# A change to a kernel

A Trainium2 kernel in raw Bass. Each change is traced through the code before it is run; then its result is given, and at the end why.

## The inputs

From the reference program:

~~~python
D_MODEL = 1024
BATCH = 1
SEQ = 512
DEPTH = 1
DEC_BATCH = 8
DEC_SEQ = 4
PAST_LEN = 4096
PAGE_SIZE = 128
HEAD_DIM = 64
NSA_HEADS = 8
NSA_KV_GROUPS = 2
NSA_REP = NSA_HEADS // NSA_KV_GROUPS
NSA_N_BRANCH = 3
CMP_BLOCK = 32
CMP_STRIDE = 16
CMP_SPAN = CMP_BLOCK // CMP_STRIDE
CMP_HIDDEN = 128
SEL_BLOCK = 64
N_SEL = 16
NSA_WINDOW = 512
BLOCKS_PER_PAGE = PAGE_SIZE // SEL_BLOCK
DIL_CONFIGS = ((128, 1), (512, 4), (2048, 16))
N_DIL_GROUPS = 3
DIL_HEADS = 8
SGU_CHUNK = 128
SGU_GROUPS = 8
SGU_WIDTH = SGU_GROUPS * HEAD_DIM
D_FF = 4 * D_MODEL
N_BRANCHES = 3
NSA_Q_W = NSA_HEADS * HEAD_DIM
NSA_KV_W = NSA_KV_GROUPS * HEAD_DIM
DIL_W = DIL_HEADS * HEAD_DIM
COL_SPLITS = (NSA_Q_W, 2 * NSA_N_BRANCH * NSA_KV_W, NSA_N_BRANCH * NSA_HEADS, 3 * N_DIL_GROUPS * DIL_W, 2 * SGU_WIDTH, N_BRANCHES * D_MODEL)
D_IN = sum(COL_SPLITS)
SPLIT_POINTS = tuple(int(c) for c in np.cumsum(COL_SPLITS)[:-1])
BLOCK_Q = 128
SEL_Q_BLOCK = 32
FORCED_SCORE = 1e4
RMS_EPS = 1e-6
~~~

The reference program's inputs, by name, type and shape:

~~~text
x_prompt: float32 [1, 512, 1024]
x_sample: float32 [8, 4, 1024]
cache_cmp_kv: float32 [320, 1, 128, 2, 2, 64]
cache_sel_kv: float32 [320, 1, 128, 2, 2, 64]
cache_win_kv: float32 [8, 1, 512, 2, 2, 64]
cache_dil1_kv: float32 [8, 1, 128, 2, 8, 64]
cache_dil2_kv: float32 [8, 1, 512, 2, 8, 64]
cache_dil3_kv: float32 [8, 1, 2048, 2, 8, 64]
page_table: int32 [8, 32]
norm_mix_g: float32 [1, 1024]
w_in: float32 [1, 1024, 10008]
cmp_pe: float32 [1, 2, 32, 64]
cmp_w1: float32 [1, 2, 2048, 128]
cmp_b1: float32 [1, 2, 128]
cmp_w2: float32 [1, 2, 128, 64]
sgu_ln_g: float32 [1, 512]
sgu_ln_b: float32 [1, 512]
sgu_w: float32 [1, 8, 128, 128]
sgu_b: float32 [1, 8, 128]
w_branch_a: float32 [1, 512, 1024]
w_branch_b: float32 [1, 512, 1024]
w_branch_c: float32 [1, 512, 1024]
w_out: float32 [1, 1024, 1024]
norm_mlp_g: float32 [1, 1024]
w_up: float32 [1, 1024, 4096]
w_down: float32 [1, 4096, 1024]
norm_final_g: float32 [1024]
~~~

## The kernel

This version passes the check below. Parts that the changes do not touch are left out, as marked.

~~~python
from contextlib import ExitStack
import numpy as np
import concourse.bass as bass
from concourse import mybir
F32 = mybir.dt.float32
I32 = mybir.dt.int32
ALU = mybir.AluOpType
ACT = mybir.ActivationFunctionType
AX = mybir.AxisListType
P = 128
D = 1024
KD = D // P
SEQ = 512
B = 8
S = 4
NS = B * S
NT = SEQ + NS
HT = NT // 2
# ... lines 19 to 22 left out
DH = 64
G = 2
R = 4
SCALE = DH ** -0.5
# ... lines 27 to 37 left out
GELU_C = 0.7978845608028654
GELU_A = 0.044715
RMS_EPS = 1e-6
LN_EPS = 1e-5
RING = 9
UNIT = KD * P
# ... lines 44 to 47 left out
C_EPS = C_ONE + P
# ... lines 49 to 67 left out
def shape_constants():
# ... lines 69 to 73 left out
    for at, d in ((C_MC, 1), (C_M4, 4), (C_M16, 16)):
# ... lines 75 to 85 left out
    at = np.arange(P)
# ... lines 87 to 108 left out
    r[:, R_SGU:R_SGU + NS] = (b[:, None] == (np.arange(NS) // S)[None, :]) & (
        s[:, None] <= (np.arange(NS) % S)[None, :])
    return c, r
U_V = 0
U_U = U_V + 4
# ... lines 114 to 120 stand in the diff
def weight_stream(w_in, w_a, w_b, w_c, w_out, w_up, w_down):
    w = np.zeros((N_UNITS, P, UNIT), np.float32)
    def cols(m, c):
        return m[:, c].reshape(-1, P, len(c)).transpose(1, 0, 2)
    def unit(u, m, c):
        w[u].reshape(P, KD, P)[:, :, :len(c)] = cols(m, c)
# ... lines 127 to 132 left out
    at = 1304 + 4608
# ... lines 134 to 136 left out
    for i in range(4):
        w[U_V + i] = v[:, 2 * i:2 * i + 2].reshape(P, UNIT)
    for p in range(4):
        for n in range(9):
            unit(U_DIL + 9 * p + n, w_in, 1304 + n * 512 + P * p + np.arange(P))
# ... lines 142 to 157 stand in the diff
        unit(U_UP + j, w_up, P * j + np.arange(P))
    for j in range(8):
        m = cols(w_down, P * j + np.arange(P))
# ... lines 161 to 184 left out
class Chain:
    def __init__(self, eng, sem):
        self.eng, self.sem, self.n, self.base, self.per = eng, sem, 0, 0, 0
    def on(self, eng):
        self.eng = eng
        return self
    def link(self, ins):
        self.n += 1
        ins.then_inc(self.sem, 1)
        self.wait()
    def count(self, ins):
        self.n += 1
        ins.then_inc(self.sem, 1)
    def wait(self):
        at = self.base + self.n
        hold(self.eng, self.sem, at)
    def enter(self, turn, per):
        self.start, self.per, self.base = self.n, per, turn * per
# ... lines 203 to 206 left out
        self.base = 0
MET = [None, 32]
def hold(eng, sem, value):
    if not isinstance(value, int):
        eng.wait_ge(*MET)
    eng.wait_ge(sem, value)
def trunk(nc, t):
    ctx = ExitStack()
    with ctx:
        def sb(name, shape, stack=ctx, dt=F32):
            return stack.enter_context(nc.sbuf_tensor(name, shape, dt))
        def sem(name):
            return ctx.enter_context(nc.semaphore(name))
        banks = [ctx.enter_context(nc.psum_tensor(f"bank{i}", [P, 512], F32)) for i in range(8)]
# ... lines 221 to 223 left out
        hT = sb("hT", [P, KD, NT])
        oaT = sb("oaT", [P, R, NT])
        obT = sb("obT", [P, 4, NT])
        ocT = sb("ocT", [P, 4, NT])
# ... lines 228 to 230 left out
        bgate = sb("bgate", [P, 2, 3])
        ident = con[:, C_ID:C_ID + P]
        ones = con[:, C_ONE:C_ONE + P]
# ... lines 234 to 240 stand in the diff
        def ring_slot(wr, u):
            return wr[:, u % RING, :]
        class Track:
            put = 0
        bulk = [("dil3", b) for b in range(B)] + [("dil2", b) for b in range(B)] \
            + [("dil1", b) for b in range(B)] + [("win", b) for b in range(B)]
        sent = {"n": 0}
        def bulk_copies(eng, n):
            for name, b in bulk[sent["n"]:sent["n"] + n]:
                src, dst = t["cache_" + name], t["new_" + name]
                w, c = src.shape[1], src.shape[2]
                n_el = (w - S) * c
                if sent["n"] and sent["n"] % 2 == 0:
                    eng.wait_ge(sm["bulk_done"], 16 * sent["n"])
# ... lines 255 to 262 left out
        def load_units(sp, wr, u0, n):
            for u in range(u0, u0 + n):
                if u >= RING:
                    sp.wait_ge(sm["w_used"], u - RING + 1)
                sp.dma_start(ring_slot(wr, u), t["w"][u]).then_inc(w_landed[u % RING], 16)
        def unit_landed(eng, u, turn=0, per=0):
# ... lines 269 to 280 left out
        xk = sb("xk", [P, KD * NT], pc)
        xT = xk[:, :].rearrange("p (k q) -> p k q", k=KD)
# ... lines 283 to 286 left out
        p1 = ExitStack()
# ... lines 288 to 339 left out
        def rms_act(act, ch, src, sqb, n, rstd, squares=True):
# ... lines 341 to 798 left out
        def att_dve(dve, ch, turn, base, widths, nsa, masks, gate=None):
# ... lines 800 to 871 left out
        s_xa = sem("chunk_joined")
# ... lines 873 to 1185 left out
        s_dr = sem("dil_tile_copied")
# ... lines 1187 to 1303 left out
        for gg in range(2):
# ... lines 1305 to 1308 left out
        for gg in range(2):
# ... lines 1310 to 1317 left out
        p4 = ExitStack()
# ... lines 1319 to 1325 left out
        imp = sb("imp", [P, NSEG + 1], p4)
        score = [sb(f"score{i}", [P, NB], p4) for i in range(2)]
        part = sb("part", [P, NB], p4)
        best = sb("best", [P, 8], p4)
# ... lines 1330 to 1335 stand in the diff
        LQ = GB * 3 * 136
        lq = [w1f[:, LQ * i:LQ * i + LQ].rearrange("p (j g c) -> p j g c", j=GB, g=3)
# ... lines 1338 to 1343 stand in the diff
        s_w = sem("window_scores_ready")
        s_wr = sem("window_scores_read")
        s_s = sem("sel_scores_ready")
        s_sr = sem("sel_scores_read")
        s_a = sem("cmp_scores_ready")
# ... lines 1349 to 1352 left out
        s_imr = sem("importance_read")
# ... lines 1354 to 1368 left out
        s_dp = sem("dil_probs_ready")
        s_dt = sem("dil_probsT_written")
        s_dc = sem("dil_probsT_read")
# ... lines 1372 to 1375 left out
        def quad_landed(eng, n):
            for who in range(2):
                got = sum(quad_shares(m)[who] for m in range(n % NQ, n + 1, NQ))
                if quad_shares(n)[who]:
                    eng.wait_ge(s_ql[n % NQ][who], 16 * got)
        def quad_read(eng, n):
            name, gg, c = QUADS[n]
            if name == "win_k":
                eng.wait_ge(s_w, gg + 1)
            elif name == "sel":
                eng.wait_ge(s_s, 8 * gg + c + 1)
            elif name == "sel_v":
                eng.wait_ge(s_e, 10 * gg + c + 1)
# ... lines 1389 to 1394 left out
        def load_quad(eng, engine, who, n):
# ... lines 1396 to 1413 left out
            if name == "win_k":
                src = t["win_k"][b].rearrange("j p n -> p j n")
            elif name == "win_v":
                src = t["win_v"][b].rearrange("j p c n -> p j (c n)")
            elif name == "dil_v":
                src = t["dil_v"][b, :, c, :].rearrange("j p n -> p j n")
            elif c == 0:
                src = t["dil_k0"][b].rearrange("j p n -> p j n")
            else:
                src = t["dil_k12"][b, (c - 1) // 2, (c - 1) % 2].rearrange("j p n -> p j n")
# ... lines 1424 to 1518 left out
        def sel_act(act, gg, c):
            act.wait_ge(s_s, 8 * gg + c + 1)
            act.activation(T[gg][:, 512 * c:512 * c + 512], banks[4 + c % 2][:, :],
                           ACT.Copy).then_inc(s_sr, 1)
# ... lines 1523 to 1543 left out
        def sel_exp_act(act, gg):
            act.wait_ge(s_sm, gg + 1)
            act.activation(T[gg][:, 0:T_NEW + S], T[gg][:, 0:T_NEW + S], ACT.Exp, scale=SCALE,
                           bias=mt[:, gg, 1:2], accum_out=dn[:, gg, 1:2])
            act.activation(T[gg][:, T_NEW + S:T_CMP], T[gg][:, T_NEW + S:T_CMP], ACT.Exp, scale=SCALE,
                           bias=mt[:, gg, 2:3], accum_out=dn[:, gg, 2:3]).then_inc(s_se, 1)
# ... lines 1550 to 1572 left out
        def dil_exp_act(act, gg):
            act.wait_ge(s_dm, gg + 1)
            act.activation(TD[gg][:, :], TD[gg][:, :], ACT.Exp, scale=SCALE, bias=md[:, gg:gg + 1],
                           accum_out=dd[:, gg:gg + 1]).then_inc(s_de, 1)
        def dil_probs_dve(dve, ch, gg):
            dve.wait_ge(s_de, gg + 1)
            ch.link(dve.reciprocal(dd[:, gg:gg + 1], dd[:, gg:gg + 1]))
            dve.tensor_scalar(TD[gg][:, :], TD[gg][:, :], dd[:, gg:gg + 1], None,
                              ALU.mult).then_inc(s_dp, 1)
# ... lines 1582 to 1587 left out
        def flip_pe(pe, gg, k):
            at = 10 * gg + k
            if k in (0, 8, 9):
                pe.wait_ge(s_sp, 3 * gg + (1, 2, 3)[(0, 8, 9).index(k)])
# ... lines 1592 to 1598 stand in the diff
                last = pe.transpose(banks[4 + at % 3][0:m, P * i:P * i + P], T[gg][:, c0:c0 + m], ident)
            last.then_inc(s_ft, 1)
        def flip_act(act, gg, k):
            at = 10 * gg + k
            act.wait_ge(s_ft, at + 1)
            if at >= 3:
                act.wait_ge(s_e, at - 2)
            bank, to = banks[4 + at % 3], pT[:, at % 3, :]
            if k < 9:
                act.activation(to, bank[:, :], ACT.Copy).then_inc(s_fc, 1)
                return
            for i, (c0, m) in enumerate(turns_of(k)):
                last = act.activation(to[0:m, P * i:P * i + P], bank[0:m, P * i:P * i + P], ACT.Copy)
            last.then_inc(s_fc, 1)
# ... lines 1613 to 1641 left out
        def spread_pe(pe, gg):
            pe.wait_ge(s_om, gg + 1)
            pe.wait_ge(s_dc, gg + 1)
            pe.matmul(banks[1][:, 0:64], om[:, :], row[:, R_SPR:R_SPR + 64], start=True,
                      stop=True).then_inc(s_os, 1)
        def spread_act(act, gg):
            act.wait_ge(s_os, gg + 1)
            act.activation(oaT[:, :, SEQ + 16 * gg:SEQ + 16 * gg + 16],
                           banks[1][:, 0:64].rearrange("p (r t) -> p r t", r=R),
                           ACT.Copy).then_inc(s_or, 1)
        def dil_flip_pe(pe, gg):
            pe.wait_ge(s_dp, gg + 1)
            pe.wait_ge(s_dsr, 2)
# ... lines 1655 to 1660 stand in the diff
                                    TD[gg][:, P * c:P * c + m], ident)
            last.then_inc(s_dt, 1)
        def dil_flip_act(act, gg):
            act.wait_ge(s_dt, gg + 1)
            if gg:
                act.wait_ge(s_dvv, 10 * gg)
            for n in range(2):
                act.activation(pTD[:, 512 * n:512 * n + 512], banks[n][:, :], ACT.Copy)
            act.activation(pTD[:, 1024:1152], banks[2][:, 0:P], ACT.Copy)
            act.activation(pTD[0:12, 1152:1280], banks[2][0:12, P:2 * P], ACT.Copy).then_inc(s_dc, 1)
        def dil_values_pe(pe, gg, c):
            if c == 0:
                pe.wait_ge(s_dc, gg + 1)
# ... lines 1674 to 1693 left out
        def dil_spread_pe(pe, gg):
            pe.wait_ge(s_dom, gg + 1)
            pe.wait_ge(s_dc, gg + 1)
# ... lines 1697 to 1699 left out
            last.then_inc(s_dos, 1)
        def dil_spread_act(act, gg):
            act.wait_ge(s_dos, gg + 1)
# ... lines 1703 to 1708 stand in the diff
            def _(sp):
                def load_new(gg):
                    for g in range(3):
# ... lines 1712 to 1726 left out
            @block.gpsimd
            def _(pool):
                for n in range(len(QUADS)):
# ... lines 1730 to 1761 stand in the diff
                ch.count(dve.memset(imp[:, :], 0.0))
                ch.link(dve.memset(qb[:, :, :], 0.0))
                for g in range(G):
# ... lines 1765 to 1801 left out
            def _(pe):
                pe.wait_ge(s_qb, 1)
                cmp_pe(pe)
# ... lines 1805 to 1813 stand in the diff
                    flip_pe(pe, gg, 0)
                    flip_pe(pe, gg, 1)
                    if gg:
                        spread_pe(pe, 0)
                        dil_spread_pe(pe, 0)
                    dil_flip_pe(pe, gg)
# ... lines 1820 to 1827 stand in the diff
        pc.close()
        FACTORS = {1: ("A11", "B11"), 2: ("A12", "B21"), 3: ("S4", "B22"), 4: ("A22", "T4"),
                   5: ("S1", "T1"), 6: ("S2", "T2"), 7: ("S3", "T3")}
        ORDER = (1, 2, 6, 7, 4, 5, 3)
        SEVEN = {2: 1, 6: 2, 7: 3, 4: 4, 5: 6, 3: 7}
        ELEVEN = {2: 2, 6: 3, 7: 4, 4: 8, 5: 10, 3: 11}
        p6 = ExitStack()
        x6 = sb("x6", [P, KD, NT], p6)
        wr7 = sb("wring7", [P, 6, UNIT], p6)
        ws = sb("wsum", [P, 2, 3, 512], p6)
        u7 = sb("u7", [P, 5, HT], p6)
        th = sb("th", [P, 3, 4 * HT], p6)
        acc = sb("acc", [P, NT], p6)
        sqt = sb("sqt", [P, 2, NT], p6)
# ... lines 1842 to 1877 stand in the diff
            if units == 2:
# ... lines 1879 to 1900 stand in the diff
             "T4": cols_of(tm[:, 2, :], 4)}
        def input_sum(dve, b, n):
            out, x, y = {"T1": ("T1", "T3", "B11"), "T2": ("T2", "B22", "T1"),
                         "T3": ("T3", "B22", "T3"), "T4": ("T4", "B21", "T2")}[n]
            return dve.tensor_tensor(b[out], b[x], b[y], ALU.subtract)
        def weight_sum(dve, w, n):
            out, x, y, op = (("S1", "S3", "A22", ALU.add), ("S2", "S1", "A11", ALU.subtract),
                             ("S3", "A11", "S3", ALU.subtract), ("S4", "A12", "S2", ALU.subtract))[n]
            return dve.tensor_tensor(w[out], w[x], w[y], op)
        def product(pe, bank, w, b, k_tiles, first, last):
            for k in range(k_tiles):
                mm = pe.matmul(bank, w[:, P * k:P * k + P], b[:, k, :], start=first and k == 0,
                               stop=last and k == k_tiles - 1)
            return mm
        def made6(eng, at, n):
            if n == 3:
                eng.wait_ge(s_bu, at + 1)
            else:
                eng.wait_ge(s_bm, 6 * at + ORDER.index(n) + 1)
        def sum_of_squares_pe(pe, hf, bank, added, ready, done):
            c = slice(HT * hf, HT * hf + HT)
            pe.wait_ge(*added)
            pe.wait_ge(*ready)
            for m, q in enumerate((acc[:, c], sqt[:, 0, c], sqt[:, 1, c])):
                mm = pe.matmul(bank, ones, q, start=m == 0, stop=m == 2)
            mm.then_inc(done, 1)
        def residual_dve(dve, x, p, p1, scale, s_done, base, made, kept, s_last):
            u2, u3 = u7[:, 0, :], u7[:, 1, :]
            def add(out, a):
                if scale == 1.0:
                    ins = dve.tensor_tensor(out, a, out, ALU.add)
                else:
                    ins = dve.scalar_tensor_tensor(out=out, in0=a, scalar=scale, in1=out,
                                                   op0=ALU.mult, op1=ALU.add)
                ins.then_inc(s_done, 1)
            def read(n):
                dve.wait_ge(s_done, base + n)
# ... lines 1938 to 1949 left out
            dve.tensor_tensor(u2, p[6], p1, ALU.add).then_inc(s_done, 1)
            made(7)
            read(3)
            dve.tensor_tensor(u3, p[7], u2, ALU.add).then_inc(s_done, 1)
# ... lines 1954 to 1977 left out
        def squares_act(act, jp, st):
            for k in (2 * jp, 2 * jp + 1):
                if k >= 3:
                    act.wait_ge(s_xa, 5 * st + k - 2)
                act.activation(acc[:, :] if k == 0 else sqt[:, k % 2, :], x6[:, k, :],
                               ACT.Square).then_inc(s_xs, 1)
        def squares_dve(dve, jp, st):
            for k in (2 * jp, 2 * jp + 1):
                dve.wait_ge(s_xs, 6 * st + k + 1)
                if k:
                    if k > 1:
                        dve.wait_ge(s_xa, 5 * st + k - 1)
                    dve.tensor_tensor(acc[:, :], acc[:, :], sqt[:, k % 2, :], ALU.add
                                      ).then_inc(s_xa, 1)
        def tiles_of_x(jp):
            return [[x6[:, 2 * jp + a, HT * b:HT * b + HT] for b in range(2)] for a in range(2)]
# ... lines 1994 to 2158 stand in the diff
        s_rd = sem("up_product_read")
        s_at = sem("activation_tile_ready")
        flat_h = hT[:, :, :].rearrange("p k q -> p (k q)")
# ... lines 2162 to 2169 left out
        TB = {}
        for g in range(4):
            for name in ("B11", "T3", "B21", "B22"):
                TB[g, name] = cols_of(homes.pop(0), 4)
        for g in range(3):
            for name in ("T1", "T2", "T4"):
# ... lines 2176 to 2182 stand in the diff
            return {"A11": a11, "A12": a12, "S3": a21, "A22": a22, "S1": s[:, 0, :], "S2": s[:, 1, :],
                    "S4": s[:, 2, :]}
        def pair_landed(eng, v):
            for x in range(U7 + 2 * v, U7 + 2 * v + 2):
# ... lines 2187 to 2202 left out
        with nc.Block() as block:
            @block.sync
            def _(sp):
# ... lines 2206 to 2209 left out
                for hf in range(2):
                    for m in range(2 if hf == 0 else 4):
                        n = 4 if hf == 0 else 2
                        sp.wait_ge(sm["h_ready"], 3 * KD + KD * hf + n * m + n)
# ... lines 2214 to 2217 left out
            def _(act):
                def root(n, hf, bank):
                    act.wait_ge(sm["ss_ready"], 2 * n + hf)
                    act.activation(rstd[:, HT * hf:HT * hf + HT], bank[:, 0:HT], ACT.Sqrt,
                                   scale=1.0 / D, bias=con[:, C_EPS:C_EPS + 1]
# ... lines 2223 to 2225 left out
                for n, at in enumerate(FIRST):
                    act.wait_ge(s_pr, n + 1) if n < 3 else act.wait_ge(s_u7, 1)
                    act.activation(u7[:, at, :], first_bank(at), ACT.Relu).then_inc(s_ar, 1)
# ... lines 2229 to 2244 left out
            def _(dve):
# ... lines 2246 to 2268 left out
                def tile_sums(i):
                    b = {n: TB[i // 4, n][:, i % 4, :]
                         for n in ("B11", "T3", "B21", "B22", "T1", "T2", "T4")}
                    for n in ("T1", "T2", "T3", "T4"):
                        ins = input_sum(dve, b, n)
# ... lines 2274 to 2339 left out
                for jp in range(4):
# ... lines 2341 to 2347 left out
                    def made(n):
                        if n == 3:
                            dve.wait_ge(s_u7, 16 + 4 * jp + 4)
                        else:
                            dve.wait_ge(s_dp, DP + 6 * jp + ORDER.index(n) + 1)
# ... lines 2353 to 2358 left out
            def _(pe):
                pair_landed(pe, 0)
                for hf in range(2):
                    for k in range(KD):
                        pe.wait_ge(sm["h_ready"], KD + KD * hf + k + 1)
                        for u in range(2):
                            mm = pe.matmul(first_bank(2 * u + hf), wr7[:, (U7 + u) % 6, P * k:P * k + P],
# ... lines 2366 to 2369 left out
                for i in range(1, 16):
                    w = weight_tiles(i)
                    pair_landed(pe, i)
                    for o, n in enumerate(ORDER):
# ... lines 2374 to 2382 left out
                        if n in (6, 7, 3):
                            pe.wait_ge(s_wt, WT + 4 * (i - 1) + {6: 2, 7: 3, 3: 4}[n])
# ... lines 2385 to 2389 left out
                for jp in range(4):
                    for g in range(4):
# ... lines 2392 to 2394 left out
                        for o, n in enumerate(ORDER):
                            if g == 0:
                                if o == 1:
                                    pe.wait_ge(s_ar, kept(15 + jp))
                                elif o == 0 and jp < 2:
                                    pe.wait_ge(s_rd, up_read(14 + jp, 7))
                                elif o == 0:
                                    pe.wait_ge(s_dr, DR + 11 * (jp - 2) + 11)
                                elif jp == 0:
                                    pe.wait_ge(s_rd, up_read(15, SEVEN[ORDER[o - 1]]))
                                else:
                                    pe.wait_ge(s_dr, DR + 11 * (jp - 1) + ELEVEN[ORDER[o - 1]])
                            if jp == 0 and o == 0:
                                pe.wait_ge(s_at, at_sums(4 * g + 3))
                            if n in (6, 7, 3):
                                pe.wait_ge(s_wt, WT + 4 * (v - 1) + {6: 2, 7: 3, 3: 4}[n])
                            a, b = FACTORS[n]
                            mm = product(pe, prod_bank7(16 + jp, n), w[a], TB[g, b], 4, g == 0,
                                         g == 3)
                            if o == 6:
                                mm.then_inc(s_u7, 1)
                            elif g == 3:
                                mm.then_inc(s_dp, 1)
                            if v == 31 and n in (5, 3):
                                hf = 0 if n == 5 else 1
# ... lines 2420 to 2426 left out
                sp.wait_ge(sm["out_done"], 48 + 16 * 6)
                sp.wait_ge(sm["store_done"], 256)
                sp.wait_ge(sm["bulk_done"], 16 * sent["n"])
# ... lines 2430 to 2436 stand in the diff
       ("w1", (P, 2, 16, HID)), ("w2", (HID, 2, DH)), ("pe_t", (P, 2, 16)), ("b1", (HID, 2)),
       ("page_table", (1, B * PAGES)), ("cmp_pages", (320, P, 256)), ("sel_pages", (320, P, 256)),
       ("win_k", (B, P, 512)), ("win_v", (B, P, 4, P)), ("dil_k0", (B, P, 512)),
       ("dil_k12", (B, 4, 2, P, 512)), ("dil_v", (B, P, 9, 512)),
# ... lines 2441 to 2443 left out
def kernel(x_prompt, x_sample, cache_cmp_kv, cache_sel_kv, cache_win_kv, cache_dil1_kv,
# ... lines 2445 to 2452 left out
    a = {
# ... lines 2454 to 2462 left out
        "bs": np.concatenate([f(sgu_b)[0], np.tile(f(sgu_b)[0, :, :S], (1, B))], 1
# ... lines 2464 to 2479 left out
    for name, shape in _IN:
# ... lines 2481 to 2483 left out
        t[name] = nc.dram_tensor(f"in_{name}", shape, mybir.dt.from_np(v.dtype),
                                 kind="ExternalInput").ap()
# ... lines 2486 to 2508 left out
~~~

## The check

Each version is built for the chip and then run in the instruction-level simulator with its race detector on. The run must end, and the outputs must be finite and agree with the reference within bounds. A version can fail by a data race, a semaphore race, a deadlock, NaN or inf, wrong values, a read of memory that it has not written, or a refusal by the build. The simulator fills memory that was never written with NaN and refuses most reads of bytes that still belong to an earlier tile.

## Change 1, to the kernel above

~~~diff
--- before.py
+++ after.py
@@ -114,7 +114,8 @@
 U_A = U_U + 4
 U_DIL = U_A + 11
 U_MIX = U_DIL + 36
-U_OUT = U_MIX + 36
+U_BR = U_MIX + 24
+U_OUT = U_BR + 12
 U_UP = U_OUT + 8
 U_DN = U_UP + 32
 N_UNITS = U_DN + 32
@@ -142,16 +143,11 @@
     at = 1304 + 4608 + 1024
     rows = np.concatenate([g * 256 + r * DH + d for r in range(R) for g in range(G)])
     br = [w_a[rows], w_b, w_c]
-    u = U_MIX
-    for f in range(13):
-        if f < 12:
-            for h in range(2):
-                unit(u + h, w_in, at + f % 3 * D + P * (2 * (f // 3) + h) + np.arange(P))
-            u += 2
-        if f:
-            w[u] = np.concatenate([cols(br[(f - 1) % 3], P * (2 * ((f - 1) // 3) + h) + np.arange(P))
-                                   for h in range(2)], 1).reshape(P, UNIT)
-            u += 1
+    for f in range(12):
+        two = [P * (2 * (f // 3) + h) + np.arange(P) for h in range(2)]
+        for h in range(2):
+            unit(U_MIX + 2 * f + h, w_in, at + f % 3 * D + two[h])
+        w[U_BR + f] = np.concatenate([cols(br[f % 3], c) for c in two], 1).reshape(P, UNIT)
     for j in range(8):
         w[U_OUT + j] = cols(w_out, P * j + np.arange(P))[:, [0, 2, 4, 6, 1, 3, 5, 7]].reshape(P, UNIT)
     for j in range(32):
@@ -234,7 +230,7 @@
         names = ("const_landed g_landed sq_ready ss_ready std_ready h_ready w_used "
                  "dve_chain act_chain bulk_done out_done store_done".split())
         sm = {n: sem(n) for n in names}
-        x_landed = [sem(f"x_landed{k}") for k in range(KD)]
+        x_landed = [sem(f"input_landed{k}") for k in range(KD)]
         w_landed = [sem(f"w_landed{i}") for i in range(RING)]
         MET[0] = sm["const_landed"]
         dve_chain = Chain(None, sm["dve_chain"])
@@ -1330,6 +1326,7 @@
         mt = sb("mt", [P, 2, 3], p4)
         dn = sb("dn", [P, 2, 3], p4)
         md = sb("md", [P, 2], p4)
+        gst = sb("gst", [P, 2, NT], p4)
         dd = sb("dd", [P, 2], p4)
         om = sb("om", [P, P], p4)
         w1f = w1[:, :, :, :].rearrange("p k j h -> p (k j h)")
@@ -1338,6 +1335,11 @@
               for i in range(2)]
         omD = w1f[:, 2 * LQ:2 * LQ + 512]
         dvn = con[0:3 * S, C_HEAD:C_HEAD + GB * 512].rearrange("p (j n) -> p j n", j=GB)
+        gw = [xk[:, UNIT * i:UNIT * i + UNIT] for i in range(2)]
+        s_gw = [x_landed[4], x_landed[5]]
+        s_gh = sem("gate_half_ready")
+        s_gr = sem("gate_half_read")
+        s_gs = sem("gate_tile_stored")
         s_ql = [[sem(f"quad_landed{i}"), sem(f"quad_landed_pool{i}")] for i in range(NQ)]
         s_vn = sem("new_values_landed")
         s_qb = sem("queries_ready")
@@ -1592,7 +1594,7 @@
             if at >= 3:
                 pe.wait_ge(s_fc, at - 2)
             elif at == 2:
-                pe.wait_ge(s_imr, 2)
+                pe.wait_ge(s_gr, GATES_K)
             else:
                 pe.wait_ge(s_sr, 16)
             for i, (c0, m) in enumerate(turns_of(k)):
@@ -1655,6 +1657,7 @@
             if gg:
                 pe.wait_ge(s_or, gg)
                 pe.wait_ge(s_dor, gg)
+                pe.wait_ge(s_gr, BEFORE_V[9])
             for c in range(10):
                 m = P if c < 9 else 12
                 last = pe.transpose(banks[c // 4][0:m, P * (c % 4):P * (c % 4) + P],
@@ -1703,6 +1706,52 @@
             act.activation(obT[:, :, SEQ + 16 * gg:SEQ + 16 * gg + 16],
                            banks[2][:, 0:64].rearrange("p (k t) -> p k t", k=4),
                            ACT.Copy).then_inc(s_dor, 1)
+        GATES_K, GATES_V = 24, 24
+        BEFORE_K = [GATES_K * i // 17 for i in range(18)]
+        BEFORE_V = [GATES_K + GATES_V * i // 18 for i in range(19)]
+        def gate_halves(gg, c, keys):
+            if keys:
+                at = c - 1 if gg == 0 else 8 + c
+                n = list(range(BEFORE_K[at], BEFORE_K[at + 1])) if at >= 0 else []
+            else:
+                n = list(range(BEFORE_V[9 * gg + c], BEFORE_V[9 * gg + c + 1])) if c < 9 else []
+            return n[:-1], n[-1:]
+        def gate_bank(h):
+            return banks[6 if h < GATES_K else 0][:, 0:HT]
+        def gate_load(act, u):
+            if u < 2:
+                act.wait_ge(s_a, 1)
+            else:
+                act.wait_ge(s_gh, 2 * u - 2)
+            act.dma_start(gw[u % 2], t["w"][U_MIX + u]).then_inc(s_gw[u % 2], 16)
+        def gate_pe(pe, halves):
+            for h in halves:
+                u, hf = h // 2, h % 2
+                if hf == 0:
+                    pe.wait_ge(s_gw[u % 2], 16 + 16 * (u // 2 + 1))
+                if h == 0:
+                    pe.wait_ge(s_imr, 2)
+                elif h == GATES_K:
+                    pe.wait_ge(s_dc, 1)
+                else:
+                    pe.wait_ge(s_gr, h)
+                for k in range(KD):
+                    mm = pe.matmul(gate_bank(h), gw[u % 2][:, P * k:P * k + P],
+                                   hT[:, k, HT * hf:HT * hf + HT], start=(k == 0), stop=(k == KD - 1))
+                mm.then_inc(s_gh, 1)
+        def gate_act(act, halves):
+            for h in halves:
+                u, hf = h // 2, h % 2
+                if hf == 0 and u >= 2:
+                    act.wait_ge(s_gs, 16 * (u - 1))
+                act.wait_ge(s_gh, h + 1)
+                act.activation(gst[:, u % 2, HT * hf:HT * hf + HT], gate_bank(h), ACT.Tanh, scale=0.5
+                               ).then_inc(s_gr, 1)
+                if hf:
+                    if u + 2 < 24:
+                        gate_load(act, u + 2)
+                    act.wait_ge(s_gr, h + 1)
+                    act.dma_start(t["scr_gates"][u], gst[:, u % 2, :]).then_inc(s_gs, 16)
         with nc.Block() as block:
             SECOND = QAT["sel_v", 1, 0]
             @block.sync
@@ -1730,32 +1779,37 @@
                     load_quad(pool, mybir.EngineType.Pool, 1, n)
             @block.scalar
             def _(act):
+                gate_load(act, 0)
+                gate_load(act, 1)
                 cmp_exp_act(act)
-                for c in range(8):
-                    sel_act(act, 0, c)
-                sel_exp_act(act, 0)
-                sel_act(act, 1, 0)
-                dil_exp_act(act, 0)
-                for c in range(1, 8):
-                    sel_act(act, 1, c)
-                for k in range(2):
-                    flip_act(act, 0, k)
-                dil_flip_act(act, 0)
-                for k in range(2, 10):
-                    flip_act(act, 0, k)
-                    if k == 3:
-                        sel_exp_act(act, 1)
-                    if k == 4:
-                        dil_exp_act(act, 1)
-                for k in range(2):
-                    flip_act(act, 1, k)
-                spread_act(act, 0)
-                dil_spread_act(act, 0)
-                dil_flip_act(act, 1)
-                for k in range(2, 10):
-                    flip_act(act, 1, k)
+                for gg in range(2):
+                    for c in range(9):
+                        mid, end = gate_halves(gg, c, True)
+                        gate_act(act, mid)
+                        if c < 8:
+                            sel_act(act, gg, c)
+                        gate_act(act, end)
+                        if gg and c == 4:
+                            sel_exp_act(act, 0)
+                            dil_exp_act(act, 0)
+                for gg in range(2):
+                    for k in range(2):
+                        flip_act(act, gg, k)
+                    if gg:
+                        spread_act(act, 0)
+                        dil_spread_act(act, 0)
+                    dil_flip_act(act, gg)
+                    for c in range(10):
+                        if c < 8:
+                            flip_act(act, gg, c + 2)
+                        mid, end = gate_halves(gg, c, False)
+                        gate_act(act, mid + end)
+                        if gg == 0 and c == 4:
+                            sel_exp_act(act, 1)
+                            dil_exp_act(act, 1)
                 spread_act(act, 1)
                 dil_spread_act(act, 1)
+                act.wait_ge(s_gs, 16 * 24)
             @block.vector
             def _(dve):
                 ch = dve_chain.on(dve)
@@ -1805,9 +1859,12 @@
                 for gg in range(2):
                     window_pe(pe, gg)
                     for c in range(9):
+                        mid, end = gate_halves(gg, c, True)
                         dil_step_pe(pe, gg, c)
+                        gate_pe(pe, mid)
                         if c < 8:
                             sel_pe(pe, gg, c)
+                        gate_pe(pe, end)
                         if gg == 0 and c == 0:
                             importance_pe(pe)
                 for gg in range(2):
@@ -1820,8 +1877,10 @@
                     for c in range(10):
                         if c < 8:
                             flip_pe(pe, gg, c + 2)
+                        mid, end = gate_halves(gg, c, False)
                         values_pe(pe, gg, c)
                         dil_values_pe(pe, gg, c)
+                        gate_pe(pe, mid + end)
                 spread_pe(pe, 1)
                 dil_spread_pe(pe, 1)
         p4.close()
@@ -1842,36 +1901,26 @@
         pA = ExitStack()
         mT = sb("mT", [P, KD, NT], pA)
         tm = sb("tm", [P, 3, 4 * HT], pA)
-        tb = sb("tb", [P, 3, 3, 2 * HT], pA)
-        gm = sb("gm", [P, 2, 4, HT], pA)
-        s_x6 = sem("x_again_landed")
+        GM = 4
+        gm = sb("gm", [P, GM, 2, NT], pA)
+        s_x6 = x_landed[6]
         s_bu = sem("merge_pair_used")
         s_bm = sem("merge_product_ready")
         s_bk = sem("merge_first_product_kept")
         s_bs = sem("merge_product_read")
         s_wm = sem("merge_weight_sums_ready")
-        s_tm = sem("merge_input_sums_ready")
-        s_gt = sem("merge_gates_ready")
+        s_gl = [x_landed[i] for i in range(GM)]
+        s_bt = sem("branch_tile_ready")
+        s_br = sem("branch_tile_read")
         s_mt = sem("merged_ready")
         s_xs = sem("x_square_ready")
         s_xa = sem("x_square_added")
         s_xl6 = sem("last_square_ready")
-        SEQ6 = []
-        for f in range(13):
-            SEQ6 += [("g", f)] if f < 12 else []
-            SEQ6 += [("b", f - 1)] if f else []
-        SEQ6 += [("o", f) for f in range(4)]
-        UNIT6 = [0]
-        for kind, f in SEQ6:
-            UNIT6 += [UNIT6[-1] + (1 if kind == "b" else 2)]
-        BASE6 = [0]
-        for kind, f in SEQ6:
-            BASE6 += [BASE6[-1] + (11 if kind == "o" else 7)]
         def stream_landed(eng, x):
             s = x % 6
-            eng.wait_ge(w_landed[s], 16 * (-(-(U_MIX - s) // RING) + x // 6 + 1))
+            eng.wait_ge(w_landed[s], 16 * (-(-U_MIX // RING) - (s >= 1) + x // 6 + 1))
         def load_stream(sp, x):
-            sp.dma_start(wr7[:, x % 6, :], t["w"][U_MIX + x]).then_inc(w_landed[x % 6], 16)
+            sp.dma_start(wr7[:, x % 6, :], t["w"][U_BR + x]).then_inc(w_landed[x % 6], 16)
         def prod_bank(at, n):
             return banks[(ORDER.index(n) - at) % 8][:, 0:HT]
         def parts(x, units, m):
@@ -1879,22 +1928,15 @@
                 a, b = wr7[:, x % 6, :], wr7[:, (x + 1) % 6, :]
                 return a[:, 0:512], a[:, 512:1024], b[:, 0:512], b[:, 512:1024]
             return tuple(wr7[:, x % 6, 256 * i:256 * i + 256] for i in range(4))
-        def weights6(at):
-            kind, f = SEQ6[at]
-            a11, a12, a21, a22 = parts(UNIT6[at], 1 if kind == "b" else 2, at)
-            n = 256 if kind == "b" else 512
-            s = [ws[:, at % 2, i, 0:n] for i in range(3)]
+        def weights6(f):
+            a11, a12, a21, a22 = parts(12 + 2 * f, 2, f)
+            s = [ws[:, f % 2, i, :] for i in range(3)]
             return {"A11": a11, "A12": a12, "S3": a21, "A22": a22, "S1": s[0], "S2": s[1], "S4": s[2]}
         def cols_of(ap, k):
             return ap.rearrange("p (k q) -> p k q", k=k)
         H = {"B11": hT[:, 0:4, 0:HT], "T3": hT[:, 0:4, HT:NT], "B21": hT[:, 4:8, 0:HT],
              "B22": hT[:, 4:8, HT:NT], "T1": cols_of(th[:, 0, :], 4), "T2": cols_of(th[:, 1, :], 4),
              "T4": cols_of(th[:, 2, :], 4)}
-        BR = []
-        for i, src in enumerate((oaT, obT, ocT)):
-            BR += [{"B11": src[:, 0:2, 0:HT], "T3": src[:, 0:2, HT:NT], "B21": src[:, 2:4, 0:HT],
-                    "B22": src[:, 2:4, HT:NT], "T1": cols_of(tb[:, i, 0, :], 2),
-                    "T2": cols_of(tb[:, i, 1, :], 2), "T4": cols_of(tb[:, i, 2, :], 2)}]
         mP = mT[:, :, :].rearrange("p (j two) q -> p j two q", two=2)
         M = {"B11": mP[:, :, 0, 0:HT], "T3": mP[:, :, 0, HT:NT], "B21": mP[:, :, 1, 0:HT],
              "B22": mP[:, :, 1, HT:NT], "T1": cols_of(tm[:, 0, :], 4), "T2": cols_of(tm[:, 1, :], 4),
@@ -1994,165 +2036,137 @@
         with nc.Block() as block:
             @block.sync
             def _(sp):
-                for x in range(6):
+                def load_gates(f):
+                    for h in range(2):
+                        sp.dma_start(gm[:, f % GM, h, :], t["scr_gates"][2 * f + h]
+                                     ).then_inc(s_gl[f % GM], 16)
+                for x in range(3):
                     load_stream(sp, x)
-                for k in range(KD):
-                    sp.dma_start(x6[:, k, :], t["xT"][:, k, :]).then_inc(s_x6, 16)
-                for x in range(6, 50):
-                    sp.wait_ge(s_bu, max(at for at in range(28) if UNIT6[at] <= x - 6) + 1)
+                for f in range(2):
+                    load_gates(f)
+                for x in range(3, 6):
                     load_stream(sp, x)
+                for f in range(2, GM):
+                    load_gates(f)
+                for x in range(6, 26):
+                    sp.wait_ge(s_bu, x - 5 if x < 18 else 12 + (x - 18) // 2 + 1)
+                    load_stream(sp, x)
+                    if x < 14:
+                        sp.wait_ge(s_br, 4 * (x - 5))
+                        load_gates(x - 2)
+                    if x < 14 and x >= 6 + 0:
+                        sp.dma_start(x6[:, x - 6, :], t["xT"][:, x - 6, :]).then_inc(s_x6, 16)
             @block.scalar
             def _(act):
-                for at, (kind, f) in enumerate(SEQ6):
-                    made6(act, at, 1)
-                    if at:
-                        act.wait_ge(s_bs, BASE6[at - 1] + (3 if SEQ6[at - 1][0] == "o" else 2))
-                    act.activation(u7[:, 4, :], prod_bank(at, 1), ACT.Copy).then_inc(s_bk, 1)
-                    if kind == "g":
-                        for q, n in ((0, 1), (2, 4), (3, 5), (1, 7)):
-                            act.wait_ge(s_bs, BASE6[at] + n)
-                            g = gm[:, f % 2, q, :]
-                            act.activation(g, g, ACT.Tanh, scale=0.5).then_inc(s_gt, 1)
-                    elif kind == "o" and f < 3:
-                        act.wait_ge(s_bs, BASE6[at] + 11)
+                for f in range(4):
+                    act.wait_ge(s_bm, 6 * f + 1)
+                    if f:
+                        act.wait_ge(s_bs, 11 * (f - 1) + 3)
+                    act.activation(u7[:, 4, :], prod_bank(f, 1), ACT.Copy).then_inc(s_bk, 1)
+                    if f < 3:
+                        act.wait_ge(s_bs, 11 * f + 11)
                         squares_act(act, f, 0)
             @block.vector
             def _(dve):
                 ch = dve_chain.on(dve)
-                def weight_sum6(at, n):
-                    if at >= 24 + 4:
-                        return
-                    w = weights6(at)
+                def weight_sum6(f, n):
                     if n == 0:
-                        for x in range(UNIT6[at], UNIT6[at + 1]):
+                        for x in range(12 + 2 * f, 14 + 2 * f):
                             stream_landed(dve, x)
-                        if at >= 2:
-                            dve.wait_ge(s_bu, at - 1)
+                        if f >= 2:
+                            dve.wait_ge(s_bu, 12 + f - 1)
                     elif n in (1, 3):
-                        dve.wait_ge(s_wm, 4 * at + (n + 1) // 2)
-                    weight_sum(dve, w, n).then_inc(s_wm, 1)
-                def input_sums(b, at, names=("T1", "T2", "T3", "T4")):
-                    for n in names:
-                        if n in ("T2", "T4"):
-                            dve.wait_ge(s_tm, at + {"T2": 1, "T4": 2}[n])
-                        input_sum(dve, b, n).then_inc(s_tm, 1)
-                input_sums(H, 0, ("T1", "T2"))
-                weight_sum6(0, 0)
-                weight_sum6(0, 1)
-                input_sums(H, 0, ("T3",))
-                weight_sum6(0, 2)
-                input_sums(H, 0, ("T4",))
-                weight_sum6(0, 3)
-                for at, (kind, f) in enumerate(SEQ6):
-                    base = BASE6[at]
-                    p = {n: prod_bank(at, n) for n in ORDER}
-                    u2, u3, c1, c2, p1 = (u7[:, n, :] for n in range(5))
-                    if kind == "o":
-                        for n in range(4):
-                            weight_sum6(at + 1, n)
-                        if f == 0:
-                            dve.wait_ge(s_x6, 16 * KD)
-                        else:
-                            squares_dve(dve, f - 1, 0)
-                        residual_dve(dve, tiles_of_x(f), p, p1, 0.5, s_bs, base,
-                                     lambda n: made6(dve, at, n), (s_bk, at + 1),
-                                     s_xl6 if f == 3 else None)
-                        continue
+                        dve.wait_ge(s_wm, 4 * f + (n + 1) // 2)
+                    weight_sum(dve, weights6(f), n).then_inc(s_wm, 1)
+                for f in range(12):
                     jp, i = f // 3, f % 3
-                    m = [[mT[:, 2 * jp + a, HT * b:HT * b + HT] for b in range(2)] for a in range(2)]
-                    g = [gm[:, f % 2, q, :] for q in range(4)]
-                    def to(q, c):
-                        return g[q] if kind == "g" else c
-                    def gated(q, c, n):
-                        if kind == "g":
-                            return
-                        dve.wait_ge(s_gt, 4 * f + {0: 1, 2: 2, 3: 3, 1: 4}[q])
-                        dve.wait_ge(s_bs, base + n)
-                        out = m[q // 2][q % 2]
-                        ins = dve.scalar_tensor_tensor(out=out if i == 0 else c, in0=g[q], scalar=1.0,
-                                                       in1=c, op0=ALU.add, op1=ALU.mult)
-                        if i == 0:
-                            ch.count(ins)
-                            return
-                        ch.link(ins)
-                        ins = dve.tensor_tensor(out, out, c, ALU.add)
-                        if i == 2:
-                            ins.then_inc(s_mt, 1)
-                        else:
-                            ch.count(ins)
-                    dve.wait_ge(s_bk, at + 1)
-                    made6(dve, at, 2)
-                    dve.tensor_tensor(to(0, c1), p[2], p1, ALU.add).then_inc(s_bs, 1)
-                    weight_sum6(at + 1, 0)
-                    gated(0, c1, 1)
-                    made6(dve, at, 6)
-                    dve.tensor_tensor(u2, p[6], p1, ALU.add).then_inc(s_bs, 1)
-                    weight_sum6(at + 1, 1)
-                    made6(dve, at, 7)
-                    dve.wait_ge(s_bs, base + 2)
-                    dve.tensor_tensor(u3, p[7], u2, ALU.add).then_inc(s_bs, 1)
-                    weight_sum6(at + 1, 2)
-                    made6(dve, at, 4)
-                    dve.wait_ge(s_bs, base + 3)
-                    dve.tensor_tensor(to(2, c2), p[4], u3, ALU.add).then_inc(s_bs, 1)
-                    weight_sum6(at + 1, 3)
-                    gated(2, c2, 4)
-                    made6(dve, at, 5)
-                    dve.tensor_tensor(to(3, c1), p[5], u3, ALU.add).then_inc(s_bs, 1)
-                    dve.tensor_tensor(u2, p[5], u2, ALU.add).then_inc(s_bs, 1)
-                    gated(3, c1, 5)
-                    made6(dve, at, 3)
-                    dve.wait_ge(s_bs, base + 6)
-                    dve.tensor_tensor(to(1, c2), p[3], u2, ALU.add).then_inc(s_bs, 1)
-                    gated(1, c2, 7)
-                    if at < 2:
-                        for n in range(2 * at, min(2 * at + 2, 3)):
-                            input_sums(BR[n], 4 + 4 * n)
-                    if kind == "b" and i == 2:
+                    dve.wait_ge(s_gl[f % GM], 16 + 32 * (f // GM + 1))
+                    for q, (h, b) in enumerate(((0, 0), (1, 0), (0, 1), (1, 1))):
+                        dve.wait_ge(s_bt, 3 * f + q + 1) if q < 3 else dve.wait_ge(s_bu, f + 1)
+                        c = slice(HT * b, HT * b + HT)
+                        g, m = gm[:, f % GM, h, c], mT[:, 2 * jp + h, c]
+                        dve.scalar_tensor_tensor(
+                            out=m if i == 0 else g, in0=g, scalar=1.0,
+                            in1=banks[4 * (f % 2) + q][:, 0:HT], op0=ALU.add,
+                            op1=ALU.mult).then_inc(s_br, 1)
+                        if i:
+                            dve.wait_ge(s_br, 4 * f + q + 1)
+                            ins = dve.tensor_tensor(m, m, g, ALU.add)
+                            if i == 2:
+                                ins.then_inc(s_mt, 1)
+                            else:
+                                ch.count(ins)
+                    if i == 1:
+                        ch.wait()
+                    if i == 2:
                         b = {n: M[n][:, jp, :] for n in M}
-                        for n, name in enumerate(("T1", "T2", "T3", "T4")):
+                        for name in ("T1", "T2", "T3", "T4"):
                             if name != "T3":
                                 dve.wait_ge(s_mt, 8 * jp + {"T1": 4, "T2": 5, "T4": 6}[name])
                             input_sum(dve, b, name).then_inc(s_mt, 1)
+                    if f == 10:
+                        for n in range(4):
+                            weight_sum6(0, n)
+                for f in range(4):
+                    if f < 3:
+                        for n in range(4):
+                            weight_sum6(f + 1, n)
+                    if f == 0:
+                        dve.wait_ge(s_x6, 16 + 16 * KD)
+                    else:
+                        squares_dve(dve, f - 1, 0)
+                    def made(n):
+                        if n == 3:
+                            dve.wait_ge(s_bu, 12 + f + 1)
+                        else:
+                            dve.wait_ge(s_bm, 6 * f + ORDER.index(n) + 1)
+                    residual_dve(dve, tiles_of_x(f), {n: prod_bank(f, n) for n in ORDER}, u7[:, 4, :],
+                                 0.5, s_bs, 11 * f, made, (s_bk, f + 1), s_xl6 if f == 3 else None)
             @block.tensor
             def _(pe):
-                for at, (kind, f) in enumerate(SEQ6):
-                    w = weights6(at)
-                    for x in range(UNIT6[at], UNIT6[at + 1]):
+                for f in range(12):
+                    stream_landed(pe, f)
+                    src = (oaT, obT, ocT)[f % 3]
+                    for q, (h, b) in enumerate(((0, 0), (1, 0), (0, 1), (1, 1))):
+                        if f >= 2:
+                            pe.wait_ge(s_br, 4 * (f - 2) + q + 1)
+                        for k in range(4):
+                            mm = pe.matmul(banks[4 * (f % 2) + q][:, 0:HT],
+                                           wr7[:, f % 6, 512 * h + P * k:512 * h + P * k + P],
+                                           src[:, k, HT * b:HT * b + HT], start=(k == 0), stop=(k == 3))
+                        mm.then_inc(s_bt if q < 3 else s_bu, 1)
+                for f in range(4):
+                    w = weights6(f)
+                    for x in range(12 + 2 * f, 14 + 2 * f):
                         stream_landed(pe, x)
                     for o, n in enumerate(ORDER):
-                        if o == 0 and at > 1:
-                            pe.wait_ge(s_bs, BASE6[at - 1])
-                        elif o == 1 and at:
-                            pe.wait_ge(s_bk, at)
-                        elif o > 1 and at:
-                            last = ELEVEN if SEQ6[at - 1][0] == "o" else SEVEN
-                            pe.wait_ge(s_bs, BASE6[at - 1] + last[ORDER[o - 1]])
+                        if f == 0:
+                            if n in (1, 2, 6, 7, 4):
+                                pe.wait_ge(s_mt, 24 + {1: 1, 2: 2, 6: 6, 7: 7, 4: 8}[n])
+                        elif o == 0 and f > 1:
+                            pe.wait_ge(s_bs, 11 * (f - 1))
+                        elif o == 1:
+                            pe.wait_ge(s_bk, f)
+                        elif o > 1:
+                            pe.wait_ge(s_bs, 11 * (f - 1) + ELEVEN[ORDER[o - 1]])
                         if n in (6, 7, 3):
-                            pe.wait_ge(s_wm, 4 * at + {6: 2, 7: 3, 3: 4}[n])
-                        if at == 0 and n in (6, 7, 4):
-                            pe.wait_ge(s_tm, {6: 2, 7: 3, 4: 4}[n])
-                        elif kind == "b" and f < 3 and n == 6:
-                            pe.wait_ge(s_tm, 4 + 4 * f + 4)
-                        elif kind == "o" and f == 0 and n in (1, 2, 6, 7, 4):
-                            pe.wait_ge(s_mt, 24 + {1: 1, 2: 2, 6: 6, 7: 7, 4: 8}[n])
+                            pe.wait_ge(s_wm, 4 * f + {6: 2, 7: 3, 3: 4}[n])
                         a, b = FACTORS[n]
-                        rhs = H if kind == "g" else BR[f % 3] if kind == "b" else M
-                        product(pe, prod_bank(at, n), w[a], rhs[b], 2 if kind == "b" else 4, True, True
+                        product(pe, prod_bank(f, n), w[a], M[b], 4, True, True
                                 ).then_inc(s_bu if n == 3 else s_bm, 1)
-                        if at == 27 and n in (5, 3):
+                        if f == 3 and n in (5, 3):
                             hf = 0 if n == 5 else 1
-                            sum_of_squares_pe(pe, hf, banks[5 if hf else 4][:, 0:HT], (s_xa, 5),
+                            sum_of_squares_pe(pe, hf, banks[4 + hf][:, 0:HT], (s_xa, 5),
                                               (s_xl6, hf + 1), sm["ss_ready"])
         pA.close()
         p7 = ExitStack()
         QT = 4 * HT
         a7 = sb("aT", [P, 14, QT], p7)
         rstd = th[:, 0, 0:NT]
-        s_dp, DP = s_bm, 6 * 28
-        s_dr, DR = s_bs, BASE6[28]
-        s_wt, WT = s_wm, 4 * 28
-        s_ar, AR = s_bk, 28
+        s_dp, DP = s_bm, 24
+        s_dr, DR = s_bs, 44
+        s_wt, WT = s_wm, 16
+        s_ar, AR = s_bk, 4
         s_u7 = sem("ffn_pair_used")
         s_th = sem("hidden_sums_ready")
         s_pr = sem("up_product_ready")
@@ -2176,7 +2190,7 @@
                 TB[g, name] = cols_of(homes.pop(0), 4)
         for name in ("T1", "T2", "T4"):
             TB[3, name] = cols_of(late.pop(0), 4)
-        U7 = U_UP - U_MIX
+        U7 = U_UP - U_BR
         def weight_tiles(v):
             a11, a12, a21, a22 = parts(U7 + 2 * v, 2, v)
             s = ws[:, v % 2, :, :]
@@ -2430,7 +2444,7 @@
 _OUTS = [("yT", (P, KD, NT)), ("kvT", (P, 6, SEQ)), ("kvS", (P, 6, NS)), ("dilT", (4, P, 6, SEQ)),
          ("new_win", (B, 512, 256)), ("new_dil1", (B, 128, 1024)), ("new_dil2", (B, 512, 1024)),
          ("new_dil3", (B, 2048, 1024)), ("sgu_v", (NS, 512))]
-_SCRATCH = [("scr_gate", (B, G, S, R, 3)), ("scr_v", (NS, 2, P))]
+_SCRATCH = [("scr_gates", (24, P, NT)), ("scr_gate", (B, G, S, R, 3)), ("scr_v", (NS, 2, P))]
 _IN = [("xT", (P, KD, NT)), ("con", (P, C_END)), ("row", (P, R_END)), ("norm_g", (P, 3, KD)),
        ("w", (N_UNITS, P, UNIT)), ("ln_g", (1, 512)), ("ln_b", (1, 512)), ("wsT", (P, 8, P)),
        ("ws4", (NS, 8, NS)), ("bs", (2, 4, P + NS)), ("half", (2, P)),
~~~

### Trace

1. The hunks, in the diff's order.
- Stream layout: `U_BR = U_MIX + 24`, with gate units in `U_MIX` and branch units in `U_BR`.
- `x_landed` semaphores renamed.
- Phase 4 gains `gst`, `gw` (a view of `xk`), `s_gw`, `s_gh`, `s_gr` and `s_gs`.
- `flip_pe` waits on `s_gr` instead of `s_imr`, and `dil_flip_pe` gains an `s_gr` wait.
- The gate helpers are new: bank 6, then bank 0, `hT`, and DRAM `scr_gates`.
- The scalar queue is reordered, and the tensor queue gains `gate_pe` calls.
- Phase 6: `tb` removed, `gm` is `[P, 4, 2, NT]`, and `s_gl`, `s_x6`, `s_bt` and `s_br` are set up. The branch product is plain.
- Phase 7 bases are DP 24, DR 44, WT 16, AR 4, and `U7 = U_UP - U_BR`. `scr_gates` is declared as 24 tiles.

2. Stream counts. U_V 0, U_U 4, U_A 8, U_DIL 19, U_MIX 55, U_BR 79, U_OUT 91, U_UP 99. Do the landing counts still agree? Units 0..54 in a ring of nine give slot 0 seven loads and slots 1..8 six. `-(-U_MIX // RING) - (s >= 1)` gives 7 and 6, so this closes. `U7` is 20, the old one was 44, and both are 2 modulo 6. The sync queue ends at x = 25 = U7 + 5, as 49 = 44 + 5 did before.

3. Phase 4 key halves. `BEFORE_K` spreads 24 halves over 17 places: `at` is -1 for gg 0 c 0, 0..7 for the rest of gg 0, and 8..16 for gg 1. Halves 0..23 are all covered. `BEFORE_V` covers 24..47 with `c < 9`. PE and the scalar queue walk the same lists around `sel_pe` and `sel_act`, so no cycle of waits shows here.

4. Banks. Keys use bank 6: h 0 waits `s_imr` 2, later halves wait `s_gr, h`. Flip `at == 2` takes bank 6 after `s_gr` 24, which is the last read. Half 24 goes to bank 0 after `s_dc` 1. The second dil flip writes bank 0 after `s_gr` 36 = `BEFORE_V[9]`. Does half 36 overwrite that flip before it is read? `dil_values_pe(1, 0)` comes before it on PE and waits `s_dc` 2. The bank order closes on the printed lines. Other users of banks 0 and 6 in the window and dil steps are left out.

5. Gate weight loads. Slot u % 2 is reused after `s_gh` ≥ 2u - 2; the last half of unit u - 2 is number 2u - 3, so its count is 2u - 2. Each slot has its own semaphore with base 16, and PE waits 16 + 16(u // 2 + 1). For u = 4 that is 64, after the x tile and loads 0, 2 and 4. Load 4 is issued only after PE has consumed unit 2, so one load per semaphore is in flight. The first two loads wait `s_a` 1; the last readers of those `xk` bytes are left out.

6. Gate stores. `gst` has two slots and all stores increment one semaphore: `act.dma_start(t["scr_gates"][u], gst[:, u % 2, :]).then_inc(s_gs, 16)`. The slot is reused after `act.wait_ge(s_gs, 16 * (u - 1))`.
- u = 0 and u = 1: no wait; store 0 and store 1 are issued. Before store 1 nothing waits for store 0; its neighbours wait only `s_gh` and `s_gr`.
- u = 2, first half: wait `s_gs` ≥ 16, then write `gst[:, 0, 0:HT]`, the bytes store 0 reads.
- u = 3: wait 32 with stores 0, 1, 2 issued.
- u = 23: wait 352 with 23 stores, totalling 368, issued.

7. Can the wait of 16 be met by store 1's increment, or by some of each? Both stores were issued on the scalar queue, with no wait ordering their increments. The Trainium skill's DMA page says completion is not FIFO per issuing engine, and that when two DMAs in flight share a semaphore the later one's early engine completions can fill an earlier count; it asks for one semaphore per in-flight slot. So 16 does not name store 0. Only the final `16 * 24` is a full total. The suspicion holds: a wait with different increments able to meet it. The same threshold also guards the overwrite of `gst`. By contrast, the printed code gives `w_landed`, `s_gw` and `s_gl` one semaphore per slot, and `bulk_copies` waits for everything sent.

8. Phase 6 gates. `load_gates` puts two DMAs on `s_gl[f % GM]`, and the vector engine waits 16 + 32(f // 4 + 1), the whole total of those issued. That closes. The scratch reads follow the scalar queue's `s_gs` 384 wait before the block ends.

9. Reuse of `gm`. At x = 7 sync waits `s_br` 8 and loads gates 5 into slot 1, the slot of f = 1. For f = 1, q = 3, `s_br` becomes 8 on the `scalar_tensor_tensor`, which writes `g`; afterwards `dve.tensor_tensor(m, m, g, ALU.add)` reads `g`. Does anything sync waits on cover that read? `s_bu` 2 comes from PE, and `s_br` precedes the read. The new DMA therefore writes `gm[:, 1, 1, HT:NT]` unordered with the add. This is a second fault, a data race, one phase later.

10. Branch bank reuse: f ≥ 2 waits `s_br` 4(f - 2) + q + 1, and the add no longer reads the bank. Output weights 12 and 13 land after `s_bu` 7 and 8, before vector needs them at f = 10. `s_mt` counts 8 per jp: four merges and four sums. `s_x6` waits 16 + 128, the full total. All close.

11. Space: `gst` adds 4352 bytes in phase 4, whose total cannot be formed; phase 6 shrinks, with 17408 bytes of `gm` against 28288 of the old `gm` and `tb`.

12. Weighing. Two unordered places stand. The store semaphore is met in phase 4 at u = 2, well before the `gm` reuse in phase 6, and its wait is ambiguous every time from u = 2 onward. The forecast is a semaphore race on `s_gs`; if the detector treats one queue's stores as ordered, the data race on `gm` would follow.

Verdict before the run: it fails with a semaphore race (chance of passing: 6 in 100).

### Result

The version failed with a semaphore race.

~~~text
SemaphoreRace: Activation (I-11979) waits for semaphore $193 gate_tile_stored >= 16, which can be met by Activation (I-11965) (incremented it to 16) and also by Activation (I-11975) (incremented it to 32): on hardware the wait may pass after either.
~~~

## Trying a fix

Step 7 found this fault: I-11979 is the u = 2 wait for 16, and I-11965 and I-11975 are stores 0 and 1. The repair gives each `gst` slot its own semaphore. Step 9's `gm` reuse must also wait until the add has read `g`.

~~~diff
--- before.py
+++ after.py
@@ -1340,5 +1340,5 @@
         s_gh = sem("gate_half_ready")
         s_gr = sem("gate_half_read")
-        s_gs = sem("gate_tile_stored")
+        s_gs = [sem("gate_tile_stored"), x_landed[7]]
         s_ql = [[sem(f"quad_landed{i}"), sem(f"quad_landed_pool{i}")] for i in range(NQ)]
         s_vn = sem("new_values_landed")
@@ -1744,5 +1744,5 @@
                 u, hf = h // 2, h % 2
                 if hf == 0 and u >= 2:
-                    act.wait_ge(s_gs, 16 * (u - 1))
+                    act.wait_ge(s_gs[u % 2], 16 * (u // 2 + u % 2))
                 act.wait_ge(s_gh, h + 1)
                 act.activation(gst[:, u % 2, HT * hf:HT * hf + HT], gate_bank(h), ACT.Tanh, scale=0.5
@@ -1752,5 +1752,5 @@
                         gate_load(act, u + 2)
                     act.wait_ge(s_gr, h + 1)
-                    act.dma_start(t["scr_gates"][u], gst[:, u % 2, :]).then_inc(s_gs, 16)
+                    act.dma_start(t["scr_gates"][u], gst[:, u % 2, :]).then_inc(s_gs[u % 2], 16)
         with nc.Block() as block:
             SECOND = QAT["sel_v", 1, 0]
@@ -1810,5 +1810,6 @@
                 spread_act(act, 1)
                 dil_spread_act(act, 1)
-                act.wait_ge(s_gs, 16 * 24)
+                act.wait_ge(s_gs[0], 16 * 12)
+                act.wait_ge(s_gs[1], 16 * 13)
             @block.vector
             def _(dve):
@@ -2053,5 +2054,5 @@
                     load_stream(sp, x)
                     if x < 14:
-                        sp.wait_ge(s_br, 4 * (x - 5))
+                        sp.wait_ge(s_br, 4 * (x - 5) + 1)
                         load_gates(x - 2)
                     if x < 14 and x >= 6 + 0:
~~~

Each slot's wait now needs every store issued on its semaphore; `x_landed[7]` likely starts at 16, like its siblings, so u = 3 waits 32. The extra `s_br` count comes after `ch.wait()` or the `s_mt` wait, so the add has read `g`; its inputs are already loaded, so no cycle arises. No space is added. The remaining risk is another use of `x_landed[7]` or a fault in left-out lines, such as a reader of `xk`. Chance of passing: 72 in 100.

The patched version passed the check.

The run confirms that the patched version passes, though not on a chip, and the end wait for 208 bears out the guess that `x_landed[7]` starts at 16. The patch cures the store fault and keeps both `gst` slots. A semaphore per slot was not the only repair: a wait for `16 * u` on the one semaphore, which is everything issued by then, would also cover store u - 2, though it would wait for store u - 1 as well. Sync now holds each `gm` reload until the next tile's first merge. That hunk was not run alone, so the run does not prove it was needed.

## Why change 1 failed

The rule that decides the case is in the message and in the Trainium skill's DMA page: two DMAs in flight must not share a semaphore on which a wait for less than their total can be met by either one's increments. Before the change the gates stayed in `gm`, with no stores to wait for. On a chip the stored gates could be wrong: some engines finishing both stores can make 16 while others still read slot 0.

The trace in hindsight. The forecast was right, by the real cause. Steps 6 and 7 decided it: the waits on `s_gs` asked for less than what was issued, from 16 against 32 at u = 2 to 352 against 368 at u = 23. Steps 3, 4 and 5 rest partly on left-out lines: the window and dil steps, and the last readers of the `xk` bytes.

The failing run settles only the store doubt. It stopped before the second fault, step 9's `gm` reuse. The patched version lacks that too: `sp.wait_ge(s_br, 4 * (x - 5) + 1)` asks at x = 7 for 9, the first merge of f = 2, which follows the `ch.wait()` that covers the adds of f = 1.

To carry over. When a change puts several DMAs on one semaphore, as for the slots of a double buffer, check each wait that asks for less than everything put on it. An increment that the wait does not count must be ordered after the wait or after the increments that it counts; if it is ordered after neither, the wait does not name the earlier DMA.
